# Rescheduling of the layer-norm parameter loads, the convolution's normalisation and second pointwise stage, and the pooling layer's hand-over across Pool, ACT, DVE and PE

A Trainium2 kernel in raw Bass, reviewed for correctness before it was run.

## The reference

~~~python
import math
import jax, jax.numpy as jnp
from jax import lax
import numpy as np
D_MODEL = 1024
BATCH = 1
SEQ = 512
DEPTH = 4
N_MIXERS = 3
N_ATTN_LAYERS = (DEPTH + 2) // 3
N_CONV_LAYERS = (DEPTH + 1) // 3
N_POOL_LAYERS = DEPTH // 3
N_HEADS = 8
HEAD_DIM = D_MODEL // N_HEADS // 2
ROT_DIM = HEAD_DIM // 4
ROPE_THETA = 500000.0
Q_BLOCK = 128
LAMBDA_STD = 0.1
CONV_WIDTH = 31
POOL_WINDOWS = (2, 4, 8, 16)
N_POOL_GROUPS = len(POOL_WINDOWS)
POOL_GROUP = D_MODEL // N_POOL_GROUPS
D_FF = int(math.ceil(8 * D_MODEL / 3 / 256) * 256)
ALPHA = float((2 * DEPTH) ** 0.25)
BETA = float((8 * DEPTH) ** -0.25)
LN_EPS = 1e-5
kernel_name = 'hybrid_diffattn_conformer_pool_deepnorm'
def _layer_norm(x, g, b):
    x32 = x.astype(jnp.float32)
    mu = jnp.mean(x32, axis=-1, keepdims=True)
    var = jnp.mean(jnp.square(x32 - mu), axis=-1, keepdims=True)
    y = (x32 - mu) * lax.rsqrt(var + LN_EPS) * g.astype(jnp.float32) + b.astype(jnp.float32)
    return y.astype(x.dtype)
def _rms_norm(x, g):
    x32 = x.astype(jnp.float32)
    y = x32 * lax.rsqrt(jnp.mean(jnp.square(x32), axis=-1, keepdims=True) + LN_EPS) * g.astype(jnp.float32)
    return y.astype(x.dtype)
def _rope_tables(seq, dtype):
    inv_freq = ROPE_THETA ** (-jnp.arange(0, ROT_DIM, 2, dtype=jnp.float32) / ROT_DIM)
    pos = jnp.arange(seq, dtype=jnp.float32)
    ang = pos[:, None] * inv_freq[None, :]
    return jnp.cos(ang).astype(dtype), jnp.sin(ang).astype(dtype)
def _partial_rope(x, cos, sin):
    half = ROT_DIM // 2
    c = cos[None, :, None, None, :]
    s = sin[None, :, None, None, :]
    x1 = x[..., :half]
    x2 = x[..., half:ROT_DIM]
    return jnp.concatenate([x1 * c - x2 * s, x2 * c + x1 * s, x[..., ROT_DIM:]], axis=-1)
def _diff_attention(x, wqkv, wo, lam, subln_g, cos, sin, lambda_init):
    B, S, _ = x.shape
    qkv = x @ wqkv
    q, k, v = jnp.split(qkv, 3, axis=-1)
    q = _partial_rope(q.reshape(B, S, N_HEADS, 2, HEAD_DIM), cos, sin)
    k = _partial_rope(k.reshape(B, S, N_HEADS, 2, HEAD_DIM), cos, sin)
    v = v.reshape(B, S, N_HEADS, 2 * HEAD_DIM)
    lam32 = lam.astype(jnp.float32)
    lam_full = (jnp.exp(jnp.sum(lam32[0] * lam32[1])) - jnp.exp(jnp.sum(lam32[2] * lam32[3]))
                + lambda_init)
    scale = HEAD_DIM ** -0.5
    n_blocks = S // Q_BLOCK
    q_blocks = q.reshape(B, n_blocks, Q_BLOCK, N_HEADS, 2, HEAD_DIM).transpose(1, 0, 2, 3, 4, 5)
    starts = jnp.arange(n_blocks, dtype=jnp.int32) * Q_BLOCK
    k_pos = jnp.arange(S, dtype=jnp.int32)
    def one_block(args):
        q_blk, start = args
        s = jnp.einsum('bqhmd,bkhmd->bhmqk', q_blk, k).astype(jnp.float32) * scale
        q_pos = start + jnp.arange(Q_BLOCK, dtype=jnp.int32)
        causal = k_pos[None, :] <= q_pos[:, None]
        s = jnp.where(causal, s, -1e30)
        p = jax.nn.softmax(s, axis=-1)
        a = p[:, :, 0] - lam_full * p[:, :, 1]
        return jnp.einsum('bhqk,bkhe->bqhe', a.astype(v.dtype), v)
    o = lax.map(one_block, (q_blocks, starts))
    o = o.transpose(1, 0, 2, 3, 4).reshape(B, S, N_HEADS, 2 * HEAD_DIM)
    o = _rms_norm(o, subln_g) * (1.0 - lambda_init)
    return o.reshape(B, S, N_HEADS * 2 * HEAD_DIM) @ wo
def _conformer_conv(x, pw1_w, pw1_b, dw_w, dw_b, ln_g, ln_b, pw2_w, pw2_b):
    h = x @ pw1_w + pw1_b
    a, gate = jnp.split(h, 2, axis=-1)
    h = a * jax.nn.sigmoid(gate)
    h = lax.conv_general_dilated(
        h, dw_w[:, None, :].astype(h.dtype), window_strides=(1,),
        padding=[(CONV_WIDTH - 1, 0)],
        dimension_numbers=('NWC', 'WIO', 'NWC'),
        feature_group_count=D_MODEL) + dw_b
    h = jax.nn.silu(_layer_norm(h, ln_g, ln_b))
    return h @ pw2_w + pw2_b
def _multiscale_pool(x, pool_w, pool_b, pool_scale):
    B, S, D = x.shape
    x32 = x.astype(jnp.float32)
    csum = jnp.concatenate([jnp.zeros((B, 1, D), jnp.float32), jnp.cumsum(x32, axis=1)], axis=1)
    t_idx = jnp.arange(S, dtype=jnp.int32)
    outs = []
    for g, w in enumerate(POOL_WINDOWS):
        cg = csum[..., g * POOL_GROUP:(g + 1) * POOL_GROUP]
        upper = cg[:, 1:]
        lower = jnp.concatenate([jnp.zeros((B, w - 1, POOL_GROUP), jnp.float32),
                                 cg[:, :S - w + 1]], axis=1)
        count = jnp.minimum(t_idx + 1, w).astype(jnp.float32)[None, :, None]
        outs.append((upper - lower) / count)
    pooled = (jnp.concatenate(outs, axis=-1) - x32).astype(x.dtype)
    y = jnp.einsum('bsgc,gcd->bsgd', pooled.reshape(B, S, N_POOL_GROUPS, POOL_GROUP), pool_w)
    return (y.reshape(B, S, D) + pool_b) * pool_scale
def _swiglu(x, w13, w2):
    h = x @ w13
    g, u = jnp.split(h, 2, axis=-1)
    return (jax.nn.silu(g) * u) @ w2
def setup_inputs(seed: int = 0) -> dict:
    key = jax.random.key(seed)
    ks = jax.random.split(key, 24)
    D = D_MODEL
    f32 = jnp.float32
    nrm = lambda k, shape, s: jax.random.normal(k, shape, f32) * s
    return {
        'x': nrm(ks[0], (BATCH, SEQ, D), 1.0),
        'attn_wqkv': nrm(ks[1], (N_ATTN_LAYERS, D, 3 * D), D ** -0.5),
        'attn_wo': nrm(ks[2], (N_ATTN_LAYERS, D, D), BETA * D ** -0.5),
        'attn_lambda': nrm(ks[3], (N_ATTN_LAYERS, 4, HEAD_DIM), LAMBDA_STD),
        'attn_subln_g': 1.0 + nrm(ks[4], (N_ATTN_LAYERS, 2 * HEAD_DIM), 0.02),
        'conv_pw1_w': nrm(ks[5], (N_CONV_LAYERS, D, 2 * D), D ** -0.5),
        'conv_pw1_b': nrm(ks[6], (N_CONV_LAYERS, 2 * D), 0.02),
        'conv_dw_w': nrm(ks[7], (N_CONV_LAYERS, CONV_WIDTH, D), CONV_WIDTH ** -0.5),
        'conv_dw_b': nrm(ks[8], (N_CONV_LAYERS, D), 0.02),
        'conv_ln_g': 1.0 + nrm(ks[9], (N_CONV_LAYERS, D), 0.02),
        'conv_ln_b': nrm(ks[10], (N_CONV_LAYERS, D), 0.02),
        'conv_pw2_w': nrm(ks[11], (N_CONV_LAYERS, D, D), BETA * D ** -0.5),
        'conv_pw2_b': nrm(ks[12], (N_CONV_LAYERS, D), 0.02),
        'pool_w': nrm(ks[13], (N_POOL_LAYERS, N_POOL_GROUPS, POOL_GROUP, POOL_GROUP), BETA * POOL_GROUP ** -0.5),
        'pool_b': nrm(ks[14], (N_POOL_LAYERS, D), 0.02),
        'pool_scale': 1.0 + nrm(ks[15], (N_POOL_LAYERS, D), 0.1),
        'ffn_w13': nrm(ks[16], (DEPTH, D, 2 * D_FF), D ** -0.5),
        'ffn_w2': nrm(ks[17], (DEPTH, D_FF, D), BETA * D_FF ** -0.5),
        'ln1_g': 1.0 + nrm(ks[18], (DEPTH, D), 0.02),
        'ln1_b': nrm(ks[19], (DEPTH, D), 0.02),
        'ln2_g': 1.0 + nrm(ks[20], (DEPTH, D), 0.02),
        'ln2_b': nrm(ks[21], (DEPTH, D), 0.02),
    }
def reference(x, attn_wqkv, attn_wo, attn_lambda, attn_subln_g,
              conv_pw1_w, conv_pw1_b, conv_dw_w, conv_dw_b, conv_ln_g, conv_ln_b,
              conv_pw2_w, conv_pw2_b, pool_w, pool_b, pool_scale,
              ffn_w13, ffn_w2, ln1_g, ln1_b, ln2_g, ln2_b):
    cos, sin = _rope_tables(x.shape[1], x.dtype)
    for i in range(DEPTH):
        mixer, j = i % N_MIXERS, i // N_MIXERS
        if mixer == 0:
            lambda_init = 0.8 - 0.6 * math.exp(-0.3 * i)
            h = _diff_attention(x, attn_wqkv[j], attn_wo[j], attn_lambda[j], attn_subln_g[j],
                                cos, sin, lambda_init)
        elif mixer == 1:
            h = _conformer_conv(x, conv_pw1_w[j], conv_pw1_b[j], conv_dw_w[j], conv_dw_b[j],
                                conv_ln_g[j], conv_ln_b[j], conv_pw2_w[j], conv_pw2_b[j])
        else:
            h = _multiscale_pool(x, pool_w[j], pool_b[j], pool_scale[j])
        x = _layer_norm(ALPHA * x + h, ln1_g[i], ln1_b[i])
        x = _layer_norm(ALPHA * x + _swiglu(x, ffn_w13[i], ffn_w2[i]), ln2_g[i], ln2_b[i])
    return x
_drawn_inputs = setup_inputs
def setup_inputs(seed=0):
    import zlib
    import numpy as np
    out = dict(_drawn_inputs(seed))
    spreads = {}
    factors = {'attn_lambda': 5.94,
     'attn_subln_g': 22.256,
     'conv_pw1_b': 8.0,
     'conv_dw_b': 8.0,
     'conv_ln_g': 24.937,
     'conv_ln_b': 23.495,
     'conv_pw2_b': 4.548,
     'pool_b': 4.57,
     'pool_scale': 3.584}
    for name, (base, spread) in spreads.items():
        noise = np.random.default_rng([zlib.crc32(name.encode()), seed]).standard_normal(out[name].shape)
        drawn = base * np.exp(spread * noise) if base else spread * noise
        out[name] = __import__('jax').numpy.asarray(drawn.astype(out[name].dtype))
    for name, factor in factors.items():
        out[name] = (out[name] * factor).astype(out[name].dtype)
    return out
~~~

## The kernel before

This version passed the check below.

Parts that the change does not touch are left out, as marked.

~~~python
import math
from contextlib import ExitStack
import numpy as np
import concourse.bass as bass
from concourse import mybir
D, SEQ, DEPTH = 1024, 512, 4
P = 128
KD = D // P
TB = SEQ // P
BANK = 512
HEADS, HD = 8, 64
ROT = HD // 4
CONV_W = 31
PAD = CONV_W - 1
WINDOWS = (2, 4, 8, 16)
DFF = int(math.ceil(8 * D / 3 / 256) * 256)
FC = DFF // P
ALPHA = float((2 * DEPTH) ** 0.25)
EPS = 1e-5
RING = 4
LEAD = 2
TAIL = 4
ORDER = (2, 3, 0, 1)
UNIT = 8 * P
IN_ORDER = (0, 1, 2, 3)
CHAINS = KD // 2
SUB = 32
ROWS = P // SUB
BLOCKS = CONV_W * ROWS
PER_PAIR = -(-BLOCKS // (KD - 2))
SEVEN_FROM, SEVEN_TO = 3, FC
SEVENS = SEVEN_TO - SEVEN_FROM
HALF = SEQ // 2
MIXER = ("attention", "convolution", "pooling")
UNITS = {"attention": (("v", KD), ("qk", 2 * HEADS), ("wo", KD)),
# ... lines 36 to 43 left out
def order_of(n):
    around_pooling = n // 2 < DEPTH and (MIXER[n // 2 % 3] == "pooling" and n % 2 == 0
                                         or n % 2 == 1 and n // 2 + 1 < DEPTH and MIXER[(n // 2 + 1) % 3] == "pooling")
    return IN_ORDER if around_pooling else ORDER
def to_pooling(b):
    return b % 2 == 0 and 0 < b < 2 * DEPTH and MIXER[b // 2 % 3] == "pooling"
def turned_before(b):
    return sum(TB for k in range(b) if not to_pooling(k))
def first_units():
# ... lines 53 to 58 left out
AHEAD = 2
AHEAD_STAGES = ("v", "pw1", "up")
# ... lines 61 to 88 left out
FORM_NUMBER = {f: n + 1 for n, f in enumerate(form_order())}
FORMS = len(FORM_NUMBER)
G_A1, G_S1, G_S23, G_A22, G_S4 = range(5)
FORM_GROUP = {"A11": G_A1, "A12": G_A1, "S1": G_S1, "S2": G_S23, "S3": G_S23, "A22": G_A22, "S4": G_S4}
FORM_PLACE = {"A11": (0, 0), "A12": (0, 1), "S2": (1, 0), "S3": (1, 1), "A22": (2, 0), "S4": (2, 1), "S1": (3, 0)}
T3, T1, T2, T4 = range(4)
LOW_PLACE = (1, 0, 2, 3)
# ... lines 96 to 111 left out
C_IDENT, C_MASK, C_COS, C_SIN = 0, P, 2 * P, 2 * P + SEQ
C_ALL = C_SIN + SEQ
T_TURN, T_SMALL, T_ALL = 0, 2 * P, 2 * P + SUB
GROUPS = len(WINDOWS)
EDGE = max(WINDOWS)
B_FIRST, B_EDGE = GROUPS * P, 2 * GROUPS * P
B_ALL = B_EDGE + GROUPS * EDGE
def build(nc, x, wqkv, wo, lam, pw1, cln_g, cln_b, pw2, pw2_b, pool_w, pool_b, pool_s, w13, w2, g1, b1, g2, b2,
          columns, constants, bands, turns, out):
    f32, f32r, bf16 = mybir.dt.float32, mybir.dt.float32r, mybir.dt.bfloat16
    ALU, ACT, AX = mybir.AluOpType, mybir.ActivationFunctionType, mybir.AxisListType
# ... lines 123 to 125 left out
    def sb(name, shape, dt=f32):
        return ctx.enter_context(nc.sbuf_tensor(name, shape, dt))
    def sem(name):
        return ctx.enter_context(nc.semaphore(name))
# ... lines 130 to 188 left out
    diag = nc.alloc_sbuf_tensor_at("diag", [P, BLOCKS, SUB], f32, offset=shared0)
    z_at = {t: s * D for s, t in enumerate(ORDER[:TB - 1])}
    z_at[ORDER[TB - 1]] = dw0 + KD * SEQ + D
    def z_nat(t):
        return hid[:, z_at[t]:z_at[t] + D]
# ... lines 194 to 196 left out
    warm = sb("warm", [P, 1])
    zeros = nc.alloc_sbuf_tensor_at("zeros", [P, BANK], bf16, offset=shared2)
    pT = hid[:, 0:KD * SEQ].rearrange("p (k n) -> p k n", n=SEQ)
    pool_wt = prob.rearrange("p a b n -> p a (b n)")
    band = diff.rearrange("p a n -> p (a n)")
    band_edge = diffT[:, 0, 0:GROUPS * EDGE]
    ps = ctx.enter_context(nc.psum_tensor("ps", [P, 8, BANK], f32))
    T_BANK, S_BANK = 3, 4
    def o_bank(j):
        return 0 if j == HEADS - 2 else 2
    raw_loaded = [sem(f"raw_loaded{r}") for r in range(RING)]
    x_loaded = [sem(f"x_loaded{t}") for t in range(TB)]
    ident_loaded, col_loaded, cst_loaded, lam_loaded = sem("ident_loaded"), sem("col_loaded"), sem("cst_loaded"), sem("lam_loaded")
    turn_loaded = sem("turn_loaded")
    ln_loaded, mix_loaded, stored = sem("ln_loaded"), sem("mix_loaded"), sem("stored")
    w_hi_done, w_lo_done, w_used = sem("w_hi_done"), sem("w_lo_done"), sem("w_used")
    a_hi_done, a_lo_done = sem("a_hi_done"), sem("a_lo_done")
    gate_done, gated = sem("gate_done"), sem("gated")
    y_ready, var_ready, rstd_ready, x_new = sem("y_ready"), sem("var_ready"), sem("rstd_ready"), sem("x_new")
    xT_ready, xT_hi_done, xT_lo_done = sem("xT_ready"), sem("xT_hi_done"), sem("xT_lo_done")
    mean_ready, sq_done, ln_centred = sem("mean_ready"), sem("sq_done"), sem("ln_centred")
    resid_ready, pool_step = sem("resid_ready"), sem("pool_step")
    setup_act, zeroed, setup_pool, lam_prod, lam_exp = (sem("setup_act"), sem("zeroed"), sem("setup_pool"),
                                                           sem("lam_prod"), sem("lam_exp"))
    v_ready, v_done = sem("v_ready"), sem("v_done")
# ... lines 222 to 224 left out
    o_squared, o_ms_done, o_rstd_done, o_normed, o_turned, oT_done = (
        sem("o_squared"), sem("o_ms_done"), sem("o_rstd_done"), sem("o_normed"),
        sem("o_turned"), sem("oT_done"))
    pool_loaded, bias_folded, pool_scaled, pT_done, pw_done = (
        sem("pool_loaded"), sem("bias_folded"), sem("pool_scaled"), sem("pT_done"), sem("pw_done"))
    mix_scratch, rope_scratch = mix_gb[:, :, 0:SEQ], mix_gb[:, :, SEQ:2 * SEQ]
    half_rot = ROT // 2
# ... lines 232 to 287 left out
    def _(sp):
# ... lines 289 to 317 left out
        def load_up(i):
            u0 = unit0[i, "up"]
            for c in range(FC):
                for h in range(2):
                    u = u0 + 2 * c + h
                    src = by_columns(w13[i], h * DFF + c * P)
                    if SEVEN_FROM <= c - 2 < SEVEN_TO:
                        p = SEVENS * i + c - 2 - SEVEN_FROM
                        sp.wait_ge(form_lo[G_S4], p + 1)
                        sp.wait_ge(form_lo[G_S1], p + 1)
                        sp.dma_start(raw[:, u % RING, :].rearrange("p (k n) -> p k n", n=P), src).then_inc(raw_loaded[u % RING], 16)
                    else:
                        load(u, src)
        def load_down(i):
            u0 = unit0[i, "down"]
            sp.wait_ge(form_lo[G_S4], SEVENS * (i + 1) - 1)
            sp.wait_ge(form_lo[G_S1], SEVENS * (i + 1) - 1)
            for c in range(2):
                sp.dma_start(raw[:, (u0 + c) % RING, :], by_rows(w2[i], c)).then_inc(raw_loaded[(u0 + c) % RING], 16)
            sp.wait_ge(form_lo[G_S4], SEVENS * (i + 1))
            sp.wait_ge(form_lo[G_S1], SEVENS * (i + 1))
            with sp.Fori(0, FC // RING) as it:
                for c in range(RING):
# ... lines 341 to 355 left out
        for i in range(DEPTH):
# ... lines 357 to 367 left out
            load_down(i)
        for s, t in enumerate(order_of(2 * DEPTH - 1)[:TB - 1]):
            sp.wait_ge(x_new, TB * (2 * DEPTH - 1) + s + 1)
            sp.dma_start(out[t * P:(t + 1) * P, :], x_nat[:, t, :]).then_inc(stored, 16)
# ... lines 372 to 377 left out
    def _(pool):
# ... lines 379 to 381 left out
        for j in range(2):
            pool.dma_start(lam_all[:, j, :], lam[j:j + 1, :].to_broadcast([P, 4 * HD])).then_inc(lam_loaded, 16)
        pool.wait_ge(setup_pool, 1)
        steps = 0
        heads = 0
        for i in range(DEPTH):
            mixer = MIXER[i % 3]
            for half, (g, b) in enumerate(((g1, b1), (g2, b2))):
                n = 2 * i + half
                if n:
                    pool.wait_ge(x_new, TB * n)
                pool.dma_start(ln_gb[:, 0, :], g[i:i + 1, :].to_broadcast([P, D])).then_inc(ln_loaded, 16)
                pool.dma_start(ln_gb[:, 1, :], b[i:i + 1, :].to_broadcast([P, D])).then_inc(ln_loaded, 16)
                if half == 1 and i + 1 < DEPTH and MIXER[(i + 1) % 3] == "convolution":
                    j = (i + 1) // 3
                    pool.dma_start(mix_gb[:, 1, :], pw2_b[j:j + 1, :].to_broadcast([P, D])).then_inc(mix_loaded, 16)
                    pool.wait_ge(lam_prod, 1)
                    pool.dma_start(turn_ident, turns).then_inc(turn_loaded, 16)
                if half == 0 and mixer == "attention":
                    with pool.Fori(0, HEADS) as h:
                        pool.wait_ge(o_ms_done, h + (heads + 1))
                        nc.gpsimd.tensor_tensor(o_rstd[:, :], o_ms[:, :], neg_half[:, :], ALU.pow).then_inc(o_rstd_done, 1)
                    heads += HEADS
                if half == 1:
                    pool.wait_ge(xT_hi_done, turned_before(n + 1))
                    pool.wait_ge(xT_lo_done, turned_before(n + 1))
                    for p in range(SEVENS):
                        m, (ug, uu) = SEVENS * i + p, seven_units(i, p)
# ... lines 410 to 414 left out
                        if m:
                            pool.wait_ge(form_lo[G_S23], m)
                        nc.gpsimd.tensor_tensor(s23[:, 0, :], low[:, 0:BANK], top[:, 0:BANK], ALU.subtract).then_inc(form_sum, 1)
                        pool.wait_ge(form_sum, 4 * m + 2)
                        nc.gpsimd.tensor_tensor(s23[:, 1, :], low[:, BANK:2 * BANK], s23[:, 0, :], ALU.subtract).then_inc(form_sum, 1)
                        pool.wait_ge(form_lo[G_A1], m + 1)
                        nc.gpsimd.tensor_tensor(top[:, BANK:2 * BANK], top[:, BANK:2 * BANK], s23[:, 0, :], ALU.subtract).then_inc(form_sum, 1)
                if to_pooling(n + 1):
                    j = (i + 1) // 3
                    pool.dma_start(mix_gb[:, 0, :], pool_s[j:j + 1, :].to_broadcast([P, D])).then_inc(mix_loaded, 16)
                    pool.dma_start(mix_gb[:, 1, :], pool_b[j:j + 1, :].to_broadcast([P, D])).then_inc(mix_loaded, 16)
                    pool.wait_ge(form_used, FORMS * (i + 1))
                    for k in range(2):
                        pool.dma_start(pool_wt[:, k, :].rearrange("p (g n) -> p g n", g=GROUPS),
                                       pool_w[j, :, k * P:(k + 1) * P, :].rearrange("g p n -> p g n")).then_inc(pool_loaded, 16)
                    pool.dma_start(band, bands[:, 0:B_EDGE]).then_inc(pool_loaded, 16)
                    pool.dma_start(band_edge, bands[:, B_EDGE:B_ALL]).then_inc(pool_loaded, 16)
                    pool.wait_ge(mix_loaded, 80)
                    pool.wait_ge(a_lo_done, chunks_before(i, "down") + 2 * RING)
                    nc.gpsimd.tensor_tensor(mix_gb[:, 1, :], mix_gb[:, 1, :], mix_gb[:, 0, :], ALU.mult).then_inc(pool_step, 1)
                    pool.wait_ge(pool_step, steps + 1)
                    nc.gpsimd.tensor_scalar(mix_gb[:, 1, :], mix_gb[:, 1, :], 1.0 / ALPHA, 1.0, ALU.mult, ALU.mult).then_inc(pool_step, 1)
                    steps += 2
                    pool.wait_ge(pool_step, steps)
                    pool.wait_ge(ln_loaded, 32 * (n + 1))
                    nc.gpsimd.tensor_tensor(ln_gb[:, 1, :], ln_gb[:, 1, :], mix_gb[:, 1, :], ALU.add).then_inc(bias_folded, 1)
                    pool.wait_ge(pool_loaded, 64)
                    for k in range(2):
                        nc.gpsimd.tensor_tensor(pool_wt[:, k, :], pool_wt[:, k, :], mix_gb[:, 0, :], ALU.mult).then_inc(pool_scaled, 1)
                if half == 0 and mixer == "convolution":
                    pool.wait_ge(mix_loaded, 16)
                    pool.dma_start(cln_g_rows, cln_g[i // 3:i // 3 + 1, :].to_broadcast([P, D])).then_inc(mix_loaded, 16)
                    pool.dma_start(cln_b_rows, cln_b[i // 3:i // 3 + 1, :].to_broadcast([P, D])).then_inc(mix_loaded, 16)
                    pool.wait_ge(xT_ready, TB * (n + 1))
                    for t in ORDER:
                        nc.gpsimd.tensor_scalar(x_nat[:, t, :], x_nat[:, t, :], ALPHA, 1.0, ALU.mult, ALU.mult).then_inc(pool_step, 1)
                        steps += 1
# ... lines 452 to 462 left out
    def _(act):
# ... lines 464 to 603 left out
        def blocks(i, half):
# ... lines 605 to 610 left out
            if b == 2 * DEPTH:
                for s in range(TB):
                    squares(s)
                return
            if to_pooling(b):
                act.wait_ge(a_lo_done, chunks_before(i, "down") + FC)
            elif half or MIXER[i % 3] != "pooling":
                for k in range(AHEAD):
                    split_w(next_unit(i, half) + k)
            squares(0)
            for s in range(TB):
                if s < TB - 1:
                    squares(s + 1)
                if s == TB - 1 and to_pooling(b):
                    for k in range(AHEAD):
                        split_w(next_unit(i, half) + k)
                elif s == TB - 1:
                    split_w(next_unit(i, half) + AHEAD)
                transposed(b, s)
        transposed(0, 0)
        split_w(0)
        transposed(0, 1)
        for k in range(1, AHEAD + 1):
            split_w(k)
        transposed(0, 2)
        transposed(0, 3)
        heads = 0
        for i in range(DEPTH):
            mixer = MIXER[i % 3]
            if mixer == "attention":
                for c in range(1, KD):
                    split_w(unit0[i, "v"] + c + LEAD)
                    if i == 0 and c == RING:
                        act.wait_ge(cst_loaded, 16)
                        nc.scalar.activation(ident_b[:, :], ident, ACT.Copy).then_inc(setup_act, 1)
                        nc.scalar.activation(mask_b[:, :], cst[:, C_MASK:C_MASK + P], ACT.Copy).then_inc(setup_act, 1)
                        act.wait_ge(lam_prod, 1)
# ... lines 648 to 705 left out
                def chunk(c):
                    act.wait_ge(oT_done, H0 + c + 1)
                    if c >= RING:
                        act.wait_ge(w_used, w0 + c - RING + 1)
                    split_a(hid[:, oT0 + c * SEQ:oT0 + (c + 1) * SEQ], c % RING)
                square(y - 1, None)
# ... lines 712 to 784 left out
    def _(dve):
# ... lines 786 to 797 left out
        def down(i, stage, n, base):
# ... lines 799 to 813 left out
            for c in range(body, body + TAIL):
                split_w(u0 + c + LEAD)
                chunk(c + LEAD)
        def normalise(i, half, s, last_unit, onward):
            n = 2 * i + half
# ... lines 819 to 826 left out
            xs, y = x_nat[:, t, :], ps[:, 2 * t:2 * t + 2, :].rearrange("p b n -> p (b n)")
            if mixer == "convolution":
                dve.wait_ge(resid_ready, s + 1)
            part = slice(s % 2, s % 2 + 1)
            link(nc.vector.scalar_tensor_tensor(xs, xs, 1.0 if mixer == "convolution" else ALPHA, y, ALU.mult, ALU.add,
                                                accum_out=row_sum[:, part]))
            nc.vector.tensor_scalar(neg_mean[:, part], row_sum[:, part], -1.0 / D, None, ALU.mult).then_inc(mean_ready, 1)
            dve.wait_ge(mean_ready, TB * n + s + 1)
            if s == 0:
                dve.wait_ge(ln_loaded, 32 * (n + 1))
                if to_pooling(n + 1):
                    dve.wait_ge(bias_folded, 1)
            centred = gate[:, :, :].rearrange("p b n -> p (b n)")
            nc.vector.scalar_tensor_tensor(centred, xs, neg_mean[:, part], ln_gb[:, 0, :], ALU.add, ALU.mult).then_inc(ln_centred, 1)
            dve.wait_ge(sq_done, TB * n + s + 1)
            nc.vector.tensor_scalar(var_eps[:, part], sq_sum[:, part], 1.0 / D, EPS, ALU.mult, ALU.add).then_inc(var_ready, 1)
            if 0 < s < TB - 1 and onward:
                transposed(n + 1, s - 1)
            dve.wait_ge(ln_centred, TB * n + s + 1)
            dve.wait_ge(rstd_ready, TB * n + s + 1)
            nc.vector.scalar_tensor_tensor(xs, centred, rstd[:, part], ln_gb[:, 1, :], ALU.mult, ALU.add).then_inc(x_new, 1)
        def normalise_last(last_unit):
            n, s = 2 * DEPTH - 1, TB - 1
            t = order_of(n)[s]
            part, halves = slice(s % 2, s % 2 + 1), [slice(h * BANK, (h + 1) * BANK) for h in range(2)]
            for h, at in enumerate(halves):
                if h == 0:
                    dve.wait_ge(y_ready, (TB - 1) * n + TB)
                else:
                    dve.wait_ge(w_used, last_unit + 1)
# ... lines 857 to 860 left out
            dve.wait_ge(mean_ready, TB * n + s + 1)
            for h, at in enumerate(halves):
                m = nc.vector.scalar_tensor_tensor(gate[:, h, :], x_nat[:, t, at], neg_mean[:, part], ln_gb[:, 0, at], ALU.add, ALU.mult)
            m.then_inc(ln_centred, 1)
            dve.wait_ge(sq_done, TB * n + s + 1)
            nc.vector.tensor_scalar(var_eps[:, part], sq_sum[:, part], 1.0 / D, EPS, ALU.mult, ALU.add).then_inc(var_ready, 1)
            dve.wait_ge(ln_centred, TB * n + s + 1)
            dve.wait_ge(rstd_ready, TB * n + s + 1)
            for h, at in enumerate(halves):
                nc.vector.scalar_tensor_tensor(x_nat[:, t, at], gate[:, h, :], rstd[:, part], ln_gb[:, 1, at], ALU.mult, ALU.add).then_inc(x_new, 1)
        def transposed(b, s):
            t = order_of(b - 1)[s]
            dve.wait_ge(xT_hi_done, turned_before(b) + s + 1)
            src = ps[:, 2 * t:2 * t + 2, :].rearrange("p b (k n) -> p (b k) n", n=P)
            at = slice(t * P, (t + 1) * P)
            nc.vector.tensor_tensor(xT_lo[:, :, at], src, xT_hi[:, :, at].bitcast(f32), ALU.subtract).then_inc(xT_lo_done, 1)
        def blocks(i, half, last_unit):
            b = 2 * i + half + 1
# ... lines 879 to 894 left out
            if onward:
                split_w(next_unit(i, half) + AHEAD)
                transposed(b, TB - 2)
                transposed(b, TB - 1)
        nc.vector.memset(zeros[:, :], 0.0).then_inc(zeroed, 1)
        def lambdas():
            dve.wait_ge(lam_loaded, 32)
# ... lines 902 to 922 left out
        for i in range(DEPTH):
            mixer = MIXER[i % 3]
            if mixer == "attention":
# ... lines 926 to 933 left out
                PER = 2 * (4 * 2 + 2)
                def at(it, n, base):
                    return base if it is None else it * (2 * n) + base
                def head_max(j, c, it):
                    k = TB * (H0 + j) + c
                    dve.wait_ge(s_ready, at(it, TB, k + 1))
                    src = ps[:, S_BANK + 2 * (c % 2):S_BANK + 2 * (c % 2) + 2, 0:(c + 1) * P]
                    nc.vector.tensor_reduce(neg_max[:, c % 2, :], src, AX.X, ALU.max, negate=True).then_inc(max_done, 1)
                def combine(j, c, it):
                    dve.wait_ge(exp_done, at(it, TB, TB * (H0 + j) + c + 1))
# ... lines 944 to 954 left out
                def norm_head(j, it):
                    dve.wait_ge(o_rstd_done, at(it, 1, H0 + j + 1))
                    nc.vector.tensor_tensor(o_nat[:, :, :], ps[:, o_bank(j), :].rearrange("p (t n) -> p t n", t=TB),
                                            o_rstd[:, :].unsqueeze(2).to_broadcast([P, TB, P]), ALU.mult).then_inc(o_normed, 1)
                def rope_first(r, it=None):
                    s, scale = r % 2, HD ** -0.5 if r % 2 == 0 else 1.0
# ... lines 961 to 1040 left out
            elif mixer == "convolution":
# ... lines 1042 to 1067 left out
                ALONE, PACE = 8, 6
# ... lines 1069 to 1086 left out
                    if c < KD - 1:
                        glued(c)
                dve.wait_ge(gated, g0 + KD)
                while y_at < totals[1]:
                    tap(1, y_at)
                    y_at += 1
                    if x_at < totals[0]:
                        tap(0, x_at)
                        x_at += 1
                def centred(s, t):
                    dve.wait_ge(conv_ready, s + 1)
                    for h in range(2):
                        st = nc.vector.bn_stats(stats[:, s % 2, h, :], ps[:, 2 * t + h, :])
                    link(st)
                    link(nc.vector.bn_aggr(mean_var[:, s % 2, :], stats[:, s % 2, :, :].rearrange("p h n -> p (h n)")))
                    nc.vector.tensor_scalar(var_eps[:, s % 2:s % 2 + 1], mean_var[:, s % 2, 1:2], EPS, None, ALU.add).then_inc(cvar_done, 1)
                    if s == 0:
                        dve.wait_ge(mix_loaded, 48)
                    nc.vector.scalar_tensor_tensor(z_nat(t), ps[:, 2 * t:2 * t + 2, :].rearrange("p b n -> p (b n)"),
                                                   mean_var[:, s % 2, 0:1], cln_g_rows, ALU.subtract, ALU.mult).then_inc(ccentred, 1)
                def scaled(s, t):
                    dve.wait_ge(crstd_done, s + 1)
                    dve.wait_ge(ccentred, s + 1)
                    nc.vector.scalar_tensor_tensor(z_nat(t), z_nat(t), rstd[:, s % 2:s % 2 + 1], cln_b_rows,
                                                   ALU.mult, ALU.add).then_inc(cnormed, 1)
                def back_lo(s, t):
                    dve.wait_ge(chi_done, s + 1)
                    src = ps[:, 2 * t:2 * t + 2, :].rearrange("p b (k n) -> p (b k) n", n=P)
                    at = slice(t * P, (t + 1) * P)
                    nc.vector.tensor_tensor(xT_lo[:, :, at], src, xT_hi[:, :, at].bitcast(f32), ALU.subtract).then_inc(clo_done, 1)
                w0 = unit0[i, "pw2"]
                for s, t in enumerate(ORDER):
                    centred(s, t)
                    scaled(s, t)
                    if s:
                        back_lo(s - 1, ORDER[s - 1])
                    if s == 1:
                        for c in range(LEAD, RING):
                            split_w(w0 + c)
                back_lo(TB - 1, ORDER[TB - 1])
                for c in range(RING, KD):
                    split_w(w0 + c)
                blocks(i, 0, unit0[i, "pw2"] + KD - 1)
            else:
                blocks(i, 0, None)
            u0, g0 = unit0[i, "up"], gated_before(i, "up")
            bank = up_bank(i, "up")
            def pair(c, it=None):
                for k in range(1 if c == 0 else 0, 2):
                    split_w(u0 + 2 * c + LEAD + k, it)
                dve.wait_ge(gate_done, (0 if it is None else it * 2) + (g0 + c + 1))
                dve.wait_ge(w_used, (0 if it is None else it * RING) + (u0 + 2 * c + 2))
# ... lines 1139 to 1144 left out
            def tokens_whole():
                turns = turned_before(2 * i + 2)
                dve.wait_ge(xT_hi_done, turns)
                dve.wait_ge(xT_lo_done, turns)
                for r, (k0, at) in enumerate(((4, HALF), (0, HALF), (0, 0), (4, 0))):
                    nc.vector.tensor_tensor(t_raw[:, r, :, :], xT_hi[:, k0:k0 + 4, at:at + HALF].bitcast(f32),
# ... lines 1151 to 1165 left out
            def form_low(p, g):
# ... lines 1167 to 1173 left out
                else:
                    f = {G_S1: "S1", G_A22: "A22", G_S4: "S4"}[g]
                    src = {G_S1: low[:, 0:BANK], G_A22: low[:, BANK:2 * BANK], G_S4: top[:, BANK:2 * BANK]}[g]
                    hi, to = form(w_hi, i, f), form(w_lo, i, f)
                nc.vector.tensor_tensor(to, src, hi.bitcast(f32), ALU.subtract).then_inc(form_lo[g], 1)
            X, Y, Z = seven_bank(i), seven_bank(i) + 1, seven_bank(i) + 2
            firsts, (u2, u3) = sums_kept(i)[0], (sums_kept(i)[1][:, h, :] for h in range(2))
# ... lines 1181 to 1219 left out
            gating(SEVEN_FROM - 2)
            form_low(0, G_S23)
            form_low(0, G_A22)
            form_low(0, G_S4)
# ... lines 1224 to 1226 left out
            for p in range(1, SEVENS):
                form_low(p, G_A1)
                make_u3_c22(p - 1)
                form_low(p, G_S1)
                form_low(p, G_S23)
                make_c21(p - 1)
                form_low(p, G_A22)
                make_c12(p - 1)
                form_low(p, G_S4)
                gating_seven(p - 1)
                make_u2(p)
            after, last = u0 + 2 * SEVEN_TO, SEVENS - 1
            split_w(after)
            split_a(hid[:, 0:SEQ], 0, chunks_before(i, "down") + 1)
            make_u3_c22(last)
            split_w(after + 1)
            if to_pooling(2 * i + 2):
                dve.wait_ge(form_lo[G_S23], SEVENS * (i + 1))
                nc.vector.memset(zeros[:, :], 0.0).then_inc(zeroed, 1)
            make_c21(last)
            split_a(hid[:, SEQ:2 * SEQ], 1, chunks_before(i, "down") + 2)
            make_c12(last)
            gating_seven(last)
            down(i, "down", FC, 0)
            blocks(i, 1, unit0[i, "down"] + FC - 1)
    @block.tensor
    def _(pe):
        def exact(dst, lhs, rhs, start, stop, check=False):
            nc.tensor.matmul(dst, lhs[0], rhs[0], start=start, stop=False, skip_group_check=check)
            nc.tensor.matmul(dst, lhs[0], rhs[1], start=False, stop=False, skip_group_check=check)
            return nc.tensor.matmul(dst, lhs[1], rhs[0], start=False, stop=stop, skip_group_check=check)
        def split_ready(u, it=None):
            step = 0 if it is None else it * RING
            pe.wait_ge(w_hi_done, step + (u + 1))
            pe.wait_ge(w_lo_done, step + (u + 1))
        def up_unit(u, bank, it=None, part=None):
            if not part:
                split_ready(u, it)
            ks = range(KD) if part is None else range(part * KD // 4, (part + 1) * KD // 4)
# ... lines 1266 to 1276 left out
        def up(i, stage, n, first_down=None):
# ... lines 1278 to 1288 left out
            X, Y, Z = seven_bank(i), seven_bank(i) + 1, seven_bank(i) + 2
# ... lines 1290 to 1295 left out
            def product(p, f):
                m, g = SEVENS * i + p, FORM_GROUP[f]
                pe.wait_ge(form_hi[g], m + 1)
                pe.wait_ge(form_lo[g], m + 1)
                if f == "A11" and p:
                    pe.wait_ge(head_done, m)
# ... lines 1302 to 1345 left out
        def chunk_ready(n, it=None):
            step = 0 if it is None else it * RING
            pe.wait_ge(a_hi_done, step + n)
            pe.wait_ge(a_lo_done, step + n)
        def turn(b, s):
            t = order_of(b - 1)[s]
            if b:
# ... lines 1353 to 1373 left out
        def turned(b):
            pe.wait_ge(xT_hi_done, turned_before(b + 1))
            pe.wait_ge(xT_lo_done, turned_before(b + 1))
        def v_block(u0, c, t):
            return down_block((xT_hi[:, c, :], xT_lo[:, c, :]), u0 + c, t, c == 0, c == KD - 1)
        def ahead(b, k):
            i, stage = b // 2, "up" if b % 2 else UNITS[MIXER[b // 2 % 3]][0][0]
            u0 = unit0[i, stage]
            if stage == "v":
                split_ready(u0 + k)
                for s, t in enumerate(order_of(b - 1)[:2]):
                    if k == 0:
                        pe.wait_ge(xT_hi_done, turned_before(b) + s + 1)
                        pe.wait_ge(xT_lo_done, turned_before(b) + s + 1)
                    v_block(u0, k, t)
            else:
                if k == 0:
                    pe.wait_ge(xT_hi_done, turned_before(b) + 2)
                    pe.wait_ge(xT_lo_done, turned_before(b) + 2)
                up_columns(u0 + k, up_bank(i, stage) + k, first_half(b))
        def turns_end(b):
# ... lines 1395 to 1429 left out
        def down_end(i, stage, n):
# ... lines 1431 to 1462 left out
            if b < 2 * DEPTH and not to_pooling(b):
                turns_end(b)
        def idle_products(n, bank=3):
            for _ in range(n):
                nc.tensor.matmul(ps[:, bank, :], zeros[:, 0:P], zeros[:, 0:BANK], start=True, stop=True)
        pe.wait_ge(zeroed, 1)
        idle_products(8)
        pe.wait_ge(ident_loaded, 16)
# ... lines 1471 to 1475 left out
        for i in range(DEPTH):
# ... lines 1477 to 1649 left out
            elif mixer == "convolution":
# ... lines 1651 to 1656 left out
                def chain(c, t):
                    at = dw0 + c * SEQ + t * P
                    return nc.tensor.transpose(conv_out(c, t), hid[:, at:at + P], ident)
                def tap(k, r, q):
                    c = turned_chunk(r, q)
                    rows, outs, at = slice(r * SUB, (r + 1) * SUB), slice(q * SUB, (q + 1) * SUB), c * (PAD + SEQ) + k
                    return nc.tensor.matmul(ps[outs, r, :], diag[rows, k * ROWS + c - CHAINS, :], hid[rows, at:at + SEQ],
                                            start=k == 0, stop=k == CONV_W - 1, tile_position=(r * SUB, q * SUB))
                def taps_turned(r, t):
                    at = dw0 + (CHAINS + r) * SEQ + t * P
                    dst = ps[:, 2 * t + 1, :].rearrange("p (d n) -> p d n", n=P)[:, :, r * SUB:(r + 1) * SUB]
                    order = turn_ident[:, T_TURN + r * SUB:T_TURN + r * SUB + P].rearrange("p (d n) -> p d n", n=SUB)
                    return nc.tensor.matmul(dst, hid[:, at:at + P], order, start=r == 0, stop=r == ROWS - 1)
                pe.wait_ge(gated, g0 + KD)
                pe.wait_ge(diag_done, BLOCKS)
                for k in range(CONV_W - 1):
                    for q in range(ROWS):
                        for r in range(ROWS):
                            tap(k, r, q)
                for r in range(ROWS):
                    for q in range(ROWS):
                        m = tap(CONV_W - 1, r, q)
                    m.then_inc(taps_done, 1)
                pe.wait_ge(turn_loaded, 16)
                for r in range(ROWS):
                    pe.wait_ge(taps_out, r + 1)
                    for t in ORDER[:2]:
                        taps_turned(r, t)
                for r in range(ROWS):
                    for t in ORDER[2:]:
                        taps_turned(r, t)
                for c in range(CHAINS - 2):
                    chain_ready(c)
                    for t in ORDER:
                        chain(c, t)
                for c in range(CHAINS - 2, CHAINS):
                    chain_ready(c)
                for t in ORDER:
                    for c in range(CHAINS - 2, CHAINS):
                        m = chain(c, t)
                    m.then_inc(conv_ready, 1)
                w0, b = unit0[i, "pw2"], 2 * i + 1
                def back(s):
                    t = ORDER[s]
                    pe.wait_ge(swished, s + 1)
                    for c in range(KD):
                        m = nc.tensor.transpose(conv_out(c, t), z_nat(t)[:, c * P:(c + 1) * P], ident)
                    m.then_inc(cback, 1)
                def first_units_of(s):
                    t = ORDER[s]
                    pe.wait_ge(chi_done, s + 1)
                    pe.wait_ge(clo_done, s + 1)
                    for c in range(RING):
                        if s == 0:
                            split_ready(w0 + c)
                        m = down_block((xT_hi[:, c, :], xT_lo[:, c, :]), w0 + c, t, c == 0, False)
                        if s == TB - 1:
                            m.then_inc(w_used, 1)
                def later_units(s):
                    t = ORDER[s]
                    for c in range(RING, KD):
                        if s == 0:
                            split_ready(w0 + c)
                        m = down_block((xT_hi[:, c, :], xT_lo[:, c, :]), w0 + c, t, False, c == KD - 1)
                        if s == TB - 1:
                            m.then_inc(w_used, 1)
                    if s < TB - 1:
                        m.then_inc(y_ready, 1)
                back(0)
                for s in range(1, TB):
                    back(s)
                    first_units_of(s - 1)
                first_units_of(TB - 1)
                for s in range(TB):
                    later_units(s)
                    if s in (1, 2):
                        turn(b, s - 1)
                turns_end(b)
            else:
                b = 2 * i + 1
                def pooled_out(t):
                    pe.wait_ge(pT_done, t + 1)
                    for g in range(GROUPS):
                        half = (g % 2) * 2 * P
                        for part in range(2):
                            m = nc.tensor.matmul(ps[:, 2 * t + g // 2, half:half + 2 * P], pT[:, 2 * g + part, t * P:(t + 1) * P],
                                                 pool_wt[:, part, g * 2 * P:(g + 1) * 2 * P],
                                                 start=g % 2 == 0 and part == 0, stop=g % 2 == 1 and part == 1)
                    m.then_inc(y_ready if t < TB - 1 else pw_done, 1)
                pe.wait_ge(pool_scaled, 2)
                pooled_out(0)
                pool_turn(b - 1, TB - 1)
                pooled_out(1)
                pooled_out(2)
                turn(b, 0)
                pooled_out(3)
                turn(b, 1)
                pe.wait_ge(zeroed, 2)
                pe.wait_ge(xT_lo_done, turned_before(b) + 1)
                idle_products(14, 0)
                turns_end(b)
            down(i, "down", FC)
    ctx.close()
def constants_of_the_shapes():
    c = np.zeros((P, C_ALL), np.float32)
    c[:, C_IDENT:C_IDENT + P] = np.eye(P)
    c[:, C_MASK:C_MASK + P] = np.where(np.arange(P)[None, :] > np.arange(P)[:, None], -1e30, 0.0)
    half = ROT // 2
    inv_freq = np.float32(500000.0) ** (-np.arange(0, ROT, 2, dtype=np.float32) / np.float32(ROT))
# ... lines 1766 to 1773 left out
def turned_identities():
    return np.concatenate([np.tile(np.eye(P), 2), np.tile(np.eye(SUB), (ROWS, 1))], axis=1).astype(np.float32)
def pooling_bands():
    c = np.zeros((P, B_ALL), np.float32)
    frm, to = np.arange(P)[:, None], np.arange(P)[None, :]
    for g, w in enumerate(WINDOWS):
# ... lines 1780 to 1784 left out
def kernel(**inputs):
# ... lines 1786 to 1815 left out
    for name, v in send.items():
        arrays[f"in_{name}"] = np.ascontiguousarray(v)
        aps[name] = nc.dram_tensor(f"in_{name}", v.shape, mybir.dt.from_np(v.dtype), kind="ExternalInput").ap()
    out = nc.dram_tensor("out", (SEQ, D), mybir.dt.float32, kind="ExternalOutput").ap()
# ... lines 1820 to 1823 left out
~~~

## The change

The change removes stalls at layer boundaries. The layer-norm gain gets its own semaphore and is fetched once the last centring has read the old one, and the bias wait moves down to the instruction that needs the bias. In the convolution, PE turns the later token blocks only when they are needed, runs small filler products to stay busy, and overlaps the first pw2 units with the transposes back. Around pooling, ACT's last pooled copy moves into the next block, PE interleaves pooled products with turns, and the old idle products with their second zero fill go away.

~~~diff
--- before.py
+++ after.py
@@ -207,8 +207,9 @@
     raw_loaded = [sem(f"raw_loaded{r}") for r in range(RING)]
     x_loaded = [sem(f"x_loaded{t}") for t in range(TB)]
     ident_loaded, col_loaded, cst_loaded, lam_loaded = sem("ident_loaded"), sem("col_loaded"), sem("cst_loaded"), sem("lam_loaded")
     turn_loaded = sem("turn_loaded")
+    gain_loaded = sem("gain_loaded")
     ln_loaded, mix_loaded, stored = sem("ln_loaded"), sem("mix_loaded"), sem("stored")
     w_hi_done, w_lo_done, w_used = sem("w_hi_done"), sem("w_lo_done"), sem("w_used")
     a_hi_done, a_lo_done = sem("a_hi_done"), sem("a_lo_done")
     gate_done, gated = sem("gate_done"), sem("gated")
@@ -388,10 +389,12 @@
             mixer = MIXER[i % 3]
             for half, (g, b) in enumerate(((g1, b1), (g2, b2))):
                 n = 2 * i + half
                 if n:
+                    pool.wait_ge(ln_centred, TB * n)
+                pool.dma_start(ln_gb[:, 0, :], g[i:i + 1, :].to_broadcast([P, D])).then_inc(gain_loaded, 16)
+                if n:
                     pool.wait_ge(x_new, TB * n)
-                pool.dma_start(ln_gb[:, 0, :], g[i:i + 1, :].to_broadcast([P, D])).then_inc(ln_loaded, 16)
                 pool.dma_start(ln_gb[:, 1, :], b[i:i + 1, :].to_broadcast([P, D])).then_inc(ln_loaded, 16)
                 if half == 1 and i + 1 < DEPTH and MIXER[(i + 1) % 3] == "convolution":
                     j = (i + 1) // 3
                     pool.dma_start(mix_gb[:, 1, :], pw2_b[j:j + 1, :].to_broadcast([P, D])).then_inc(mix_loaded, 16)
@@ -435,9 +438,9 @@
                     pool.wait_ge(pool_step, steps + 1)
                     nc.gpsimd.tensor_scalar(mix_gb[:, 1, :], mix_gb[:, 1, :], 1.0 / ALPHA, 1.0, ALU.mult, ALU.mult).then_inc(pool_step, 1)
                     steps += 2
                     pool.wait_ge(pool_step, steps)
-                    pool.wait_ge(ln_loaded, 32 * (n + 1))
+                    pool.wait_ge(ln_loaded, 16 * (n + 1))
                     nc.gpsimd.tensor_tensor(ln_gb[:, 1, :], ln_gb[:, 1, :], mix_gb[:, 1, :], ALU.add).then_inc(bias_folded, 1)
                     pool.wait_ge(pool_loaded, 64)
                     for k in range(2):
                         nc.gpsimd.tensor_tensor(pool_wt[:, k, :], pool_wt[:, k, :], mix_gb[:, 0, :], ALU.mult).then_inc(pool_scaled, 1)
@@ -625,9 +628,12 @@
                     for k in range(AHEAD):
                         split_w(next_unit(i, half) + k)
                 elif s == TB - 1:
                     split_w(next_unit(i, half) + AHEAD)
-                transposed(b, s)
+                if s < TB - 1 or not to_pooling(b):
+                    transposed(b, s)
+                if s == 0 and to_pooling(b - 1):
+                    transposed(b - 1, TB - 1)
         transposed(0, 0)
         split_w(0)
         transposed(0, 1)
         for k in range(1, AHEAD + 1):
@@ -832,19 +838,21 @@
                                                 accum_out=row_sum[:, part]))
             nc.vector.tensor_scalar(neg_mean[:, part], row_sum[:, part], -1.0 / D, None, ALU.mult).then_inc(mean_ready, 1)
             dve.wait_ge(mean_ready, TB * n + s + 1)
             if s == 0:
-                dve.wait_ge(ln_loaded, 32 * (n + 1))
-                if to_pooling(n + 1):
-                    dve.wait_ge(bias_folded, 1)
+                dve.wait_ge(gain_loaded, 16 * (n + 1))
             centred = gate[:, :, :].rearrange("p b n -> p (b n)")
             nc.vector.scalar_tensor_tensor(centred, xs, neg_mean[:, part], ln_gb[:, 0, :], ALU.add, ALU.mult).then_inc(ln_centred, 1)
             dve.wait_ge(sq_done, TB * n + s + 1)
             nc.vector.tensor_scalar(var_eps[:, part], sq_sum[:, part], 1.0 / D, EPS, ALU.mult, ALU.add).then_inc(var_ready, 1)
             if 0 < s < TB - 1 and onward:
                 transposed(n + 1, s - 1)
             dve.wait_ge(ln_centred, TB * n + s + 1)
             dve.wait_ge(rstd_ready, TB * n + s + 1)
+            if s == 0:
+                dve.wait_ge(ln_loaded, 16 * (n + 1))
+                if to_pooling(n + 1):
+                    dve.wait_ge(bias_folded, 1)
             nc.vector.scalar_tensor_tensor(xs, centred, rstd[:, part], ln_gb[:, 1, :], ALU.mult, ALU.add).then_inc(x_new, 1)
         def normalise_last(last_unit):
             n, s = 2 * DEPTH - 1, TB - 1
             t = order_of(n)[s]
@@ -1092,15 +1100,16 @@
                     y_at += 1
                     if x_at < totals[0]:
                         tap(0, x_at)
                         x_at += 1
-                def centred(s, t):
+                def moments(s, t):
                     dve.wait_ge(conv_ready, s + 1)
                     for h in range(2):
                         st = nc.vector.bn_stats(stats[:, s % 2, h, :], ps[:, 2 * t + h, :])
                     link(st)
                     link(nc.vector.bn_aggr(mean_var[:, s % 2, :], stats[:, s % 2, :, :].rearrange("p h n -> p (h n)")))
                     nc.vector.tensor_scalar(var_eps[:, s % 2:s % 2 + 1], mean_var[:, s % 2, 1:2], EPS, None, ALU.add).then_inc(cvar_done, 1)
+                def centred(s, t):
                     if s == 0:
                         dve.wait_ge(mix_loaded, 48)
                     nc.vector.scalar_tensor_tensor(z_nat(t), ps[:, 2 * t:2 * t + 2, :].rearrange("p b n -> p (b n)"),
                                                    mean_var[:, s % 2, 0:1], cln_g_rows, ALU.subtract, ALU.mult).then_inc(ccentred, 1)
@@ -1114,16 +1123,22 @@
                     src = ps[:, 2 * t:2 * t + 2, :].rearrange("p b (k n) -> p (b k) n", n=P)
                     at = slice(t * P, (t + 1) * P)
                     nc.vector.tensor_tensor(xT_lo[:, :, at], src, xT_hi[:, :, at].bitcast(f32), ALU.subtract).then_inc(clo_done, 1)
                 w0 = unit0[i, "pw2"]
-                for s, t in enumerate(ORDER):
-                    centred(s, t)
-                    scaled(s, t)
-                    if s:
-                        back_lo(s - 1, ORDER[s - 1])
-                    if s == 1:
-                        for c in range(LEAD, RING):
-                            split_w(w0 + c)
+                moments(0, ORDER[0])
+                centred(0, ORDER[0])
+                scaled(0, ORDER[0])
+                moments(1, ORDER[1])
+                centred(1, ORDER[1])
+                scaled(1, ORDER[1])
+                back_lo(0, ORDER[0])
+                for c in range(LEAD, RING):
+                    split_w(w0 + c)
+                for s in range(2, TB):
+                    moments(s, ORDER[s])
+                    centred(s, ORDER[s])
+                    back_lo(s - 1, ORDER[s - 1])
+                    scaled(s, ORDER[s])
                 back_lo(TB - 1, ORDER[TB - 1])
                 for c in range(RING, KD):
                     split_w(w0 + c)
                 blocks(i, 0, unit0[i, "pw2"] + KD - 1)
@@ -1239,11 +1254,8 @@
             split_w(after)
             split_a(hid[:, 0:SEQ], 0, chunks_before(i, "down") + 1)
             make_u3_c22(last)
             split_w(after + 1)
-            if to_pooling(2 * i + 2):
-                dve.wait_ge(form_lo[G_S23], SEVENS * (i + 1))
-                nc.vector.memset(zeros[:, :], 0.0).then_inc(zeroed, 1)
             make_c21(last)
             split_a(hid[:, SEQ:2 * SEQ], 1, chunks_before(i, "down") + 2)
             make_c12(last)
             gating_seven(last)
@@ -1676,38 +1688,47 @@
                 for r in range(ROWS):
                     for q in range(ROWS):
                         m = tap(CONV_W - 1, r, q)
                     m.then_inc(taps_done, 1)
+                def awake(n, t):
+                    for _ in range(n):
+                        nc.tensor.matmul(ps[:, 2 * t + 1, 0:P], ident_b[:, :], ident_b[:, :], start=True, stop=True)
+                def turned_block(t):
+                    for r in range(ROWS):
+                        taps_turned(r, t)
                 pe.wait_ge(turn_loaded, 16)
                 for r in range(ROWS):
                     pe.wait_ge(taps_out, r + 1)
                     for t in ORDER[:2]:
                         taps_turned(r, t)
-                for r in range(ROWS):
-                    for t in ORDER[2:]:
-                        taps_turned(r, t)
                 for c in range(CHAINS - 2):
                     chain_ready(c)
                     for t in ORDER:
                         chain(c, t)
+                awake(10, ORDER[3])
                 for c in range(CHAINS - 2, CHAINS):
                     chain_ready(c)
-                for t in ORDER:
+                def last_chains(t):
                     for c in range(CHAINS - 2, CHAINS):
                         m = chain(c, t)
                     m.then_inc(conv_ready, 1)
+                last_chains(ORDER[0])
+                last_chains(ORDER[1])
+                turned_block(ORDER[2])
+                last_chains(ORDER[2])
+                awake(60, ORDER[3])
                 w0, b = unit0[i, "pw2"], 2 * i + 1
                 def back(s):
                     t = ORDER[s]
                     pe.wait_ge(swished, s + 1)
                     for c in range(KD):
                         m = nc.tensor.transpose(conv_out(c, t), z_nat(t)[:, c * P:(c + 1) * P], ident)
                     m.then_inc(cback, 1)
-                def first_units_of(s):
+                def first_units_of(s, cs):
                     t = ORDER[s]
                     pe.wait_ge(chi_done, s + 1)
                     pe.wait_ge(clo_done, s + 1)
-                    for c in range(RING):
+                    for c in cs:
                         if s == 0:
                             split_ready(w0 + c)
                         m = down_block((xT_hi[:, c, :], xT_lo[:, c, :]), w0 + c, t, c == 0, False)
                         if s == TB - 1:
@@ -1722,12 +1743,16 @@
                             m.then_inc(w_used, 1)
                     if s < TB - 1:
                         m.then_inc(y_ready, 1)
                 back(0)
+                awake(16, ORDER[3])
+                turned_block(ORDER[3])
+                last_chains(ORDER[3])
                 for s in range(1, TB):
+                    first_units_of(s - 1, range(2))
                     back(s)
-                    first_units_of(s - 1)
-                first_units_of(TB - 1)
+                    first_units_of(s - 1, range(2, RING))
+                first_units_of(TB - 1, range(RING))
                 for s in range(TB):
                     later_units(s)
                     if s in (1, 2):
                         turn(b, s - 1)
@@ -1744,17 +1769,14 @@
                                                  start=g % 2 == 0 and part == 0, stop=g % 2 == 1 and part == 1)
                     m.then_inc(y_ready if t < TB - 1 else pw_done, 1)
                 pe.wait_ge(pool_scaled, 2)
                 pooled_out(0)
+                pooled_out(1)
                 pool_turn(b - 1, TB - 1)
-                pooled_out(1)
+                turn(b, 0)
                 pooled_out(2)
-                turn(b, 0)
+                turn(b, 1)
                 pooled_out(3)
-                turn(b, 1)
-                pe.wait_ge(zeroed, 2)
-                pe.wait_ge(xT_lo_done, turned_before(b) + 1)
-                idle_products(14, 0)
                 turns_end(b)
             down(i, "down", FC)
     ctx.close()
 def constants_of_the_shapes():
~~~

## The check

The check is the build for the chip, then a run in the instruction-level simulator with its race detector on. The run must end, and the outputs must be finite and agree with the reference within bounds. The ways it can end:

A. it passes
B. a data race: two accesses to the same memory (SBUF, PSUM or DRAM) that nothing orders, a PSUM bank conflict among them
C. a semaphore race: a wait that different increments can meet, or an increment or clear that is not ordered with a wait and can change what the wait sees
D. deadlock or hang: instructions wait on each other for ever, whether the build finds the cycle, the simulator stops, or the run times out
E. NaN or inf turns up in an output or on the way
F. wrong values: finite, but they differ from the reference by more than the check allows
G. a read of memory that was never written or still holds another tile's data, or an access out of bounds
H. the build refuses the kernel: no space, an operand or instruction that the hardware rules do not allow, or a check of the builder such as low-precision accumulation
I. the chip stops the program with an error

## The review, before the run

**DVE order in the convolution (least trusted place).** For `s >= 2` DVE now runs `back_lo(s - 1, ...)` before `scaled(s, ...)`.
- `back_lo(1)` waits `chi_done >= 2`. ACT produces that after PE's `back(1)`, which waits `swished >= 2`. That count needs `cnormed` 2, which `scaled(1)` has already given.
- Before `back(1)`, PE runs `first_units_of(0, range(2))`. It needs `chi_done` 1, `clo_done` 1 and the first two pw2 units, none of which depends on `scaled(2)`.
- The chain closes only if ACT copies block `s-1` back before it swishes block `s`. That ACT loop is not shown and not changed. With the opposite order, ACT would wait for `cnormed` 3 while DVE waits for `chi_done` 2, a hang.
- `s = 1` keeps the old order, so `back_lo(0)` is safe either way.

**Convolution PSUM.** `ORDER` is (2, 3, 0, 1), so `awake(..., ORDER[3])` writes bank 3.
- The taps used banks 0 to 3. PE has passed `pe.wait_ge(taps_out, r + 1)` up to 4 before the first `awake`.
- Here DVE first reads bank 3 in `moments(3)`, after the fourth `conv_ready`. That increment comes from `last_chains(ORDER[3])`, behind `turned_block(ORDER[3])`.
- `taps_turned` has `start=r == 0`. By the Trainium skill's "PSUM — Partial Sum Buffer", this clears the written-bits of the whole bank over the quadrants written, so filler data is never added to.
- `back(0)` and the first pw2 units of t=2 use banks 4 and 5, away from the deferred work on banks 0 to 3.

**Convolution SBUF.** The deferred turns read `hid` from `dw0` to `dw0 + KD * SEQ`.
- Early `z_nat` writes go to columns 0 to 3071, which held convolution inputs. The last goes to `dw0 + KD*SEQ + D`. Neither overlaps the deferred sources.
- Both final `chain_ready` waits still precede the first `conv_ready`, so input reads are finished before `z_nat` overwrites them.
- `ident_b` is set up only in layer 0 and serves attention again in layer 3, so it should still be live in layer 1.
- `mean_var`, `var_eps` and `rstd` slots `s % 2` are reused only after `scaled(s-2)`.

**pw2 counts.** `range(2)` plus `range(2, RING)` covers each unit once. `start` stays at `c == 0`, and the four `w_used` increments still come only at `s == TB - 1`.

**Gain and bias.** `ln_centred` rises by 4 per norm, so `pool.wait_ge(ln_centred, TB * n)` means every read of the old `ln_gb[:, 0, :]` is done.
- `gain_loaded` and `ln_loaded` each get 16 per norm, and all visible waits use `16 * (n + 1)`.
- Only one transfer per semaphore is in flight. This avoids the shared-semaphore trap in the skill's "DMA: Bandwidth & Descriptors".
- `bias_folded` is waited on before DVE's read of `ln_gb[:, 1, :]` in `normalise`. Pool's fold needs nothing from that `x_new`, so no cycle arises.

**Pooling, b = 5.**
- PE issues `pooled_out(0)`, `pooled_out(1)`, `pool_turn(4, 3)`, `turn(5, 0)`, `pooled_out(2)`, `turn(5, 1)`, `pooled_out(3)`.
- ACT issues squares 0 and 1, `transposed(5, 0)`, `transposed(4, 3)`, squares 2, and so on. Squares 1 needs the mean of block 1, hence `pooled_out(1)`, which precedes `turn(5, 0)`.
- `pooled_out(3)` waits `pT_done` 4, which ACT gives before squares 2. No cycle results.
- With windows of at most 16, `pool_turn(4, 3)` needs `x_nat` blocks 2 and 3. DVE overwrites block 2 only after `pooled_out(2)`, and block 3 only after `pw_done`.
- Banks 6 and 7 are rewritten by `pooled_out(3)` only after the fourth `pT_done`.

**Removed idle products.** The second `zeroed` increment and its only visible wait go together. `turns_end` already runs after the convolution with no preceding `xT_lo_done` wait, and `ahead` waits for `turned_before(b) + 2` itself.

**Numerics.** The same operations run on the same values. Only the filler is new, and it is overwritten.

Chances: A 76%, B 6%, C 2%, D 10%, E 1%, F 2%, G 1%, H 1%, I 1%.

Forecast: A

## The result

The version passed the check. It also gave the right result on a Trainium2 chip.

## Which parts matter

Each of these was run through the same check:

- the change without its part at lines 629 to 847 (from `transposed(b, s)`) of the kernel before: deadlocked ("DeadlockException: Deadlock detected! / simulate(): machine quiescent with 55 timeline(s) still parked — deadlock: /   core 0 I-11315: parked on DeviceAcquire { device: Engine { engine: PE, component: WAIT_STAGE }, role: OTHER, parts: DeviceParts { mask: 65535, mode: 0 } }")

## Why

The version passed the check and gave the right result on the chip. The arguments below follow the printed code; only the first has a run with a part left out.

**Gain and bias loads.** The gain of `ln_gb` now increments `gain_loaded`, so `ln_loaded` rises by 16 per norm instead of 32.
- Every printed wait was moved to match: DVE's `dve.wait_ge(gain_loaded, 16 * (n + 1))` and `dve.wait_ge(ln_loaded, 16 * (n + 1))`, and Pool's `pool.wait_ge(ln_loaded, 16 * (n + 1))`.
- The run without the part at lines 629 to 847 kept DVE's old `dve.wait_ge(ln_loaded, 32 * (n + 1))` before the centring, and deadlocked.
- At n = 0, s = 0 DVE needs 32 and Pool has issued only one bias load, worth 16. In code order, Pool's next bias load stands behind the new `pool.wait_ge(ln_centred, TB * n)`, which is 4 at n = 1. DVE's first `ln_centred` increment stands behind the wait for 32. Each waits for the other.
- The message names a parked PE instruction and 55 parked timelines, not this pair. The counts alone are enough for the hang.

The reuse of the gain half is ordered by `ln_centred`. It reaches `TB * n` only when all four centrings of the earlier norm are done. By itself, a target one lower would not cover the last of the four centrings.

**The ACT deferral around pooling** was left out in the same run, so that run does not show whether it is needed. With it, ACT does `transposed(5, 0)` before `transposed(4, TB - 1)`. PE issues `pool_turn(b - 1, TB - 1)` and `turn(b, 0)` ahead of `pooled_out(3)`, which waits `pe.wait_ge(pT_done, t + 1)`, that is 4. With `pooled_out(3)` ahead of `turn(b, 0)`, PE would wait for ACT's deferred copy while ACT waited for the turn. ACT's `transposed` is not printed, so this rests on its waiting for that turn and on the deferred copy giving `pT_done`; that order was not run.

**DVE and PE in the convolution.** `back_lo(s - 1, ...)` now precedes `scaled(s, ...)` for s of 2 and 3.
- DVE's `back_lo(1)` needs `chi_done` 2, from ACT's copy after PE's `back(1)`. `back(1)` needs `swished` 2, fed by `scaled(1)`, which is earlier in DVE's order.
- ACT's loop is not printed. Had it swished block 2 before copying block 1 back, it would have held DVE for ever. The pass rules that out.
- `last_chains(ORDER[3])` stands before the loop of `back(s)` for s from 1. Placed after the loop, `back(3)` would wait `swished` 4 while DVE's `moments(3)` waited `conv_ready` 4. Not run.

**Filler products.** `awake` writes columns 0 to 127 of bank 3, since `ORDER[3]` is 1.
- All four `taps_out` waits precede it, so no tap sum is lost.
- `turned_block(ORDER[3])` and `last_chains(ORDER[3])` follow every `awake`. The first product of `taps_turned` has `start=r == 0`, so the block is rebuilt with nothing added to filler.
- The chain outputs for token block 1 written earlier lie in bank 2 by the `(b k)` layout that `back_lo` reads.
- Filler after `turned_block(ORDER[3])` would have overwritten real columns.

**SBUF.** The postponed turns read `hid` between `dw0` and `dw0 + KD * SEQ`. `z_nat` writes columns 0 to 3071 and the place at `dw0 + KD * SEQ + D`, so the two do not meet if `dw0`, which is not printed, is at least 3072. The pass is consistent with that.

**Idle products.** The second zero fill and `pe.wait_ge(zeroed, 2)` were removed together. The wait alone would have hung.

The evidence does not settle whether each remaining hunk is needed on its own.

## On a chip

The version gave the right result on a Trainium2 chip, so values are not left open. Whether the `awake` products and the removal of the idle products help the clock is not shown; the Trainium skill's "TensorE: Matmul & The Clock Gate" says the array slows after an idle window of about 3.4 µs, and no timing is printed.

## The review in hindsight

The forecast was right. Two steps decided it. The first was the count of 16 per norm on both semaphores against waits of `16 * (n + 1)`. The run that left out that DVE part, together with the ACT deferral, deadlocked, and the counts account for it: at n = 0 the old 32 cannot be reached while DVE waits for it.

The second was the chain for `back_lo(s - 1)` before `scaled(s)`, traced through `chi_done`, `swished` and `cnormed`. The review said openly that it depended on an ACT loop that is not shown, and the pass settled it.

One real gap: for pooling the review listed PE's and ACT's orders and wrote "No cycle results" without saying which order would close one. The tight place is `pooled_out(3)` against `turn(b, 0)`, because ACT now gives the fourth `pT_done` only after `transposed(5, 0)`. The liveness of `ident_b` was left at "should", though filler results are always overwritten.

## What to carry to other kernels

When one semaphore's increments are split over two, recount every wait on every engine: one old target left behind can be unreachable, as the counts show for the run with a part left out. When an engine's step is moved past another, write out the order of every engine involved and ask which earlier instruction supplies each count. Before adding filler matmuls with `start=True` to a PSUM bank, check that no accumulation group is open in any column of that bank, since the start clears the written-bits of the whole bank over the quadrants written. Check also that no other engine accesses the bank while they run, and that real data in their columns is read before them or rebuilt after them with a starting product.
